# A change to a kernel

A Trainium2 kernel in Tile. Each change is traced through the code before it is run; then its result is given, and at the end why.

## The inputs

From the reference program:

~~~python
D_MODEL = 1024
BATCH = 1
SEQ = 1024
DEPTH = 2
HEAD_DIM = 64
ROT_DIM = HEAD_DIM // 4
ROPE_THETA = 500000.0
A_HEADS = (D_MODEL // 2) // (2 * HEAD_DIM)
B_HEADS = (D_MODEL // 2) // HEAD_DIM
KV_LORA = D_MODEL // 4
IDX_HEADS = 4
IDX_DIM = 64
TOPK_MAX = 256
QBLOCK = 128
C_WIDTH = D_MODEL // 2
CONV_W = 3
POOL_WINDOWS = (2, 4, 8, 16)
POOL_WIDTH = D_MODEL // 2
POOL_GROUP = POOL_WIDTH // len(POOL_WINDOWS)
MEM_LEN = 256
X_HEADS = 4
X_HEAD_DIM = D_MODEL // 8
D_FF = 4 * D_MODEL
EPS = 1e-6
N_EVEN = (DEPTH + 1) // 2
N_ODD = DEPTH // 2
EVEN_SPLITS = (A_HEADS * 2 * HEAD_DIM, A_HEADS * 2 * HEAD_DIM, A_HEADS * 2 * HEAD_DIM,
               B_HEADS * HEAD_DIM, KV_LORA, IDX_HEADS * IDX_DIM, IDX_DIM, IDX_HEADS)
EVEN_IN = sum(EVEN_SPLITS)
ODD_SPLITS = (C_WIDTH, C_WIDTH, C_WIDTH, POOL_WIDTH)
ODD_IN = sum(ODD_SPLITS)
kernel_name = 'hybrid_diff_dsa_conv_pool_trunk'
~~~

The reference program's inputs, by name, type and shape:

~~~text
x: float32 [1, 1024, 1024]
mem: float32 [1, 256, 1024]
positions: int32 [1, 1024]
g_mix: float32 [2, 1024]
g_xattn: float32 [2, 1024]
g_mem: float32 [2, 1024]
g_mlp: float32 [2, 1024]
wq_x: float32 [2, 1024, 512]
wkv_x: float32 [2, 1024, 1024]
gq_x: float32 [2, 128]
gk_x: float32 [2, 128]
wo_x: float32 [2, 512, 1024]
w_up: float32 [2, 1024, 4096]
w_down: float32 [2, 4096, 1024]
w_in_e: float32 [1, 1024, 2628]
gq_a: float32 [1, 64]
gk_a: float32 [1, 64]
lam_q1: float32 [1, 64]
lam_k1: float32 [1, 64]
lam_q2: float32 [1, 64]
lam_k2: float32 [1, 64]
g_sub_a: float32 [1, 128]
g_kv_b: float32 [1, 256]
w_kv_up_b: float32 [1, 256, 1024]
gq_b: float32 [1, 64]
gk_b: float32 [1, 64]
g_kidx: float32 [1, 64]
w_out_e: float32 [1, 1024, 1024]
w_in_o: float32 [1, 1024, 2048]
conv_w: float32 [1, 3, 512]
w_pool: float32 [1, 4, 128, 128]
pool_scale: float32 [1, 512]
w_out_o: float32 [1, 1024, 1024]
~~~

## The kernel

This version passes the check below. Parts that the changes do not touch are left out, as marked.

~~~python
from contextlib import ExitStack
import numpy as np
import concourse.bass as bass
import concourse.tile as tile
from concourse import mybir
from concourse.masks import make_identity
F32 = mybir.dt.float32
F32R = mybir.dt.float32r
BF = mybir.dt.bfloat16
I32 = mybir.dt.int32
AF = mybir.ActivationFunctionType
ALU = mybir.AluOpType
# ... lines 13 to 15 left out
P = 128
D = 1024
S = 1024
NC = D // P
NT = S // P
HW_ = 512
EPS = 1e-6
TOPK = 256
NEG = -1e30
# ... lines 25 to 27 left out
EXT = [max(256, (t + 1) * P) for t in range(NT)]
EOFF = [sum(EXT[:t]) for t in range(NT + 1)]
SOFF = [sum(EXT[2:t]) for t in range(2, NT + 1)]
def drain(gen):
    for _ in gen:
        pass
def weave(side, filler, each=None):
    owed = 0.0
    for want in side:
        owed += want if each is None else each
        while owed > 0:
            v = next(filler, None)
            if v is None:
                break
            owed -= v
def body(tc, x, mem, positions, g_mix, g_xattn, g_mem, g_mlp, wq_x, wkv_x, gq_x, gk_x,
         wo_x, w_up, w_down, w_in_e, gq_a, gk_a, lam_q1, lam_k1, lam_q2, lam_k2,
         g_sub_a, g_kv_b, w_kv_up_b, gq_b, gk_b, g_kidx, w_out_e, w_in_o, conv_w,
# ... lines 46 to 48 left out
    V = nc.vector
    G = nc.gpsimd
    dbg = dbg or {}
    def tap(name, ap):
        if name in dbg:
            nc.gpsimd.dma_start(dbg[name], ap)
    top = ExitStack()
    def pool(name, space=None, st=top, bufs=1, **kw):
        if space is not None:
            kw["space"] = space
        return st.enter_context(tc.tile_pool(name=name, bufs=bufs, **kw))
    cp = pool("const")
    dr = pool("dram", DRAM)
    auxp = pool("aux")
    def aux(name, dt=F32):
        return auxp.tile([P, 1040], dt, name=name, tag="aux", bufs=8)
    nc.scalar.preload_act_table_set("natural_log_exp_and_others")
    ident = cp.tile([P, P], F32, name="ident")
    make_identity(nc, ident)
    ones_d = cp.tile([P, P], F32, name="ones_d")
    G.memset(ones_d, 1.0 / D)
    ones_h = cp.tile([P, P], F32, name="ones_h")
    G.memset(ones_h, 1.0 / P)
    epst = cp.tile([P, 1], F32, name="epst")
    G.memset(epst, EPS)
    grow = cp.tile([P, P], F32, name="grow")
    G.memset(grow, 0.0)
    gat = {}
    row = 0
    for nm, ap in (("g_mix", g_mix), ("g_xattn", g_xattn), ("g_mem", g_mem), ("g_mlp", g_mlp),
                   ("conv_w", conv_w.rearrange("o i c -> (o i) c")), ("pool_scale", pool_scale),
# ... lines 80 to 86 stand in the diff
    def gc(nm, i):
        j = gat[nm] + i
        return gcol[:, j:j + 1]
    def split(src, H, L, scale=None, E=None):
        if scale is None:
            act(H, src, AF.Copy)
            (E or V).tensor_sub(L, src, H.bitcast(F32))
        else:
            act(H, src, AF.Copy, scale=scale)
            V.scalar_tensor_tensor(L, src, scale, H.bitcast(F32), op0=ALU.mult, op1=ALU.subtract)
    def zero(o, like):
        V.tensor_scalar(o, like, BIG, 0.0, op0=ALU.is_gt, op1=ALU.mult)
    def mm3(ps, a, b, first, last):
        (aH, aL), (bH, bL) = a, b
        nc.tensor.matmul(ps, aH, bH, start=first, stop=False)
        nc.tensor.matmul(ps, aH, bL, start=False, stop=False)
        nc.tensor.matmul(ps, aL, bH, start=False, stop=last)
    def newton(o, v, y, t, eps):
        V.scalar_tensor_tensor(t, v, eps, y, op0=ALU.add, op1=ALU.mult)
        V.scalar_tensor_tensor(t, t, -0.5, y, op0=ALU.mult, op1=ALU.mult)
        V.scalar_tensor_tensor(o, t, 1.5, y, op0=ALU.add, op1=ALU.mult)
    def rsqrt(o, ms, y, t, scale=1.0):
        if scale != 1.0:
            V.tensor_scalar(ms, ms, scale, None, op0=ALU.mult)
        act(y, ms, AF.Ln, bias=epst)
        act(y, y, AF.Exp, scale=-0.5)
        newton(o, ms, y, t, EPS)
    xTd = dr.tile([NC, P, S], F32, name="xTd")
    qkvd = dr.tile([S, 8, 3, P], F32, name="qkvd")
    mkvd = dr.tile([2, 2, P, 1024], F32, name="mkvd")
    def mk_w(st, n):
        wp = pool("wp", st=st, reuse_waits="tile")
        def wunit(src, a, b, name, E=None, HL=None):
            raw = wp.tile([P, 1024], F32, name=name + "r", tag="wr", bufs=2)
            nc.sync.dma_start(raw[:, :a * b].rearrange("p (a b) -> p a b", a=a), src)
            if HL is None:
                HL = (wp.tile([P, 1024], F32R, name=name + "h", tag="wh", bufs=n),
                      wp.tile([P, 1024], F32R, name=name + "l", tag="wl", bufs=n))
            H, L = HL
            split(raw[:, :a * b], H[:, :a * b], L[:, :a * b], E=E)
            return (H[:, :a * b].rearrange("p (a b) -> p a b", a=a),
                    L[:, :a * b].rearrange("p (a b) -> p a b", a=a))
        return wunit
    def kcols(w, c0, n):
        return w.rearrange("(c p) n -> p c n", p=P)[:, :, c0:c0 + n]
    att = ExitStack()
    ap_ = pool("att", st=att)
    bias = ap_.tile([P, EOFF[NT]], BF, name="bias")
    fq = ap_.tile([P, NT, 16], F32, name="fq")
# ... lines 136 to 144 stand in the diff
                    channel_multiplier=1)
    G.memset(tri[:, P:], NEG)
    V.tensor_copy(bias[:, 0:256], tri)
    G.memset(bias[:, 256:384], 0.0)
    V.tensor_copy(bias[:, 384:512], tri[:, :P])
    p1 = ExitStack()
    lp = pool("p1", st=p1)
    opp = pool("op1", st=p1)
    psp = pool("ps1", PSUM, st=p1)
    wunit = mk_w(p1, 4)
    def mm(name):
        return psp.tile([P, 512], F32, name=name, tag="mm", bufs=8)
    def op(name):
        return opp.tile([P, HW_], F32R, name=name, tag="op", bufs=32)
    def tmp(name, dt=F32):
# ... lines 160 to 173 stand in the diff
    ssq = sm("ssq", [P, NT])
    r = sm("r", [P, NT])
    r16 = sm("r16", [P, NT])
    ry = sm("ry", [P, NT])
    rt = sm("rt", [P, NT])
    xg = [[None] * NC for _ in range(2)]
    def prep_x(hf):
        for c in range(NC):
            ps = mm("xtp")
            for i in range(4):
                nc.tensor.transpose(ps[:, i * P:(i + 1) * P], xs[4 * hf + i][:, c * P:(c + 1) * P], ident)
            H, L = op("xgH"), op("xgL")
            split(ps, H, L, gc("g_mix", c))
            xg[hf][c] = (H, L)
            xc = tmp("xc")
            if c % 2:
                V.tensor_copy(xc, ps)
# ... lines 191 to 197 stand in the diff
            act(jk, xs[t][:, :D], AF.Square, accum_out=ssq[:, t:t + 1])
# ... lines 199 to 206 stand in the diff
    nc.scalar.dma_start(posi, positions.rearrange("o (t p) -> p (o t)", p=P))
    posf = sm("posf", [P, NT])
    V.tensor_copy(posf, posi)
    ang = lp.tile([P, NT, 8], F32, name="ang", tag="qky", bufs=4)
    for i in range(8):
        V.tensor_scalar(ang[:, :, i], posf, INV[i], None, op0=ALU.mult)
    nn = lp.tile([P, NT, 8], F32, name="nn", tag="qky", bufs=4)
    rr = lp.tile([P, NT, 8], F32, name="rr", tag="qky", bufs=4)
    c1, c2 = 6.25, 17.0 / 512.0
    rest = 2 * np.pi - c1 - c2
    c3 = float(np.round(rest * 2 ** 22) / 2 ** 22)
    c4 = float(np.float32(rest - c3))
    MAGIC = 12582912.0
    V.tensor_scalar(nn, ang, float(1 / (2 * np.pi)), None, op0=ALU.mult)
    V.tensor_scalar(nn, nn, MAGIC, None, op0=ALU.add)
    V.tensor_scalar(nn, nn, MAGIC, None, op0=ALU.subtract)
    for cc, src in ((c1, ang), (c2, rr), (c3, rr), (c4, rr)):
        V.scalar_tensor_tensor(rr, nn, -cc, src, op0=ALU.mult, op1=ALU.add)
    V.tensor_scalar(rr, rr, 0.5, None, op0=ALU.mult)
    r2 = lp.tile([P, NT, 8], F32, name="r2", tag="qky", bufs=4)
    V.tensor_mul(r2, rr, rr)
    def horner(o, cs):
        V.tensor_scalar(o, r2, cs[-1], cs[-2], op0=ALU.mult, op1=ALU.add)
        for cc in cs[-3::-1]:
            V.tensor_mul(o, o, r2)
            V.tensor_scalar(o, o, cc, None, op0=ALU.add)
    fac = [1.0]
    for i in range(1, 16):
        fac.append(fac[-1] * i)
# ... lines 236 to 238 left out
    V.scalar_tensor_tensor(sinT, nn, 2.0, rr, op0=ALU.mult, op1=ALU.mult)
    V.scalar_tensor_tensor(cosT, nn, -2.0, nn, op0=ALU.mult, op1=ALU.mult)
    V.tensor_scalar(cosT, cosT, 1.0, None, op0=ALU.add)
    def grow_bc(ap, n, nm, **kw):
        t_ = lp.tile([P, n], F32, name=nm, **kw)
        nc.scalar.dma_start(t_, ap.to_broadcast([P, n]))
        return t_
    gqa = grow_bc(gq_a, 64, "gqa")
    gka = grow_bc(gk_a, 64, "gka")
    gqb = grow_bc(gq_b, 64, "gqb")
    gkb = grow_bc(gk_b, 64, "gkb")
    gki = grow_bc(g_kidx, 64, "gki")
    l1 = grow_bc(lam_q1, 64, "l1", tag="qky", bufs=4)
    l2 = grow_bc(lam_k1, 64, "l2", tag="qky", bufs=4)
    l3 = grow_bc(lam_q2, 64, "l3", tag="qky", bufs=4)
    l4 = grow_bc(lam_k2, 64, "l4", tag="qky", bufs=4)
    le = sm("le", [P, 2])
    V.tensor_mul(l1, l1, l2)
    V.tensor_mul(l3, l3, l4)
    V.tensor_reduce(le[:, 0:1], l1, axis=AX.X, op=ALU.add)
    V.tensor_reduce(le[:, 1:2], l3, axis=AX.X, op=ALU.add)
# ... lines 260 to 299 stand in the diff
    kiT = aux("kiT", F32R)
    def idx_fin(hf):
        sl = slice(4 * hf, 4 * hf + 4)
        kiv = idxs[:, sl, 256:320]
        ksq = tmp("ksq")[:, :256].rearrange("p (a b) -> p a b", a=4)
        act(ksq, kiv, AF.Square)
        V.tensor_reduce(ki_ms[:, sl], ksq, axis=AX.X, op=ALU.add)
        rsqrt(kf[:, sl], ki_ms[:, sl], ry[:, sl], rt[:, sl], 1.0 / 64)
        V.tensor_mul(kiv, kiv, kf[:, sl, None].to_broadcast([P, 4, 64]))
        V.tensor_mul(kiv, kiv, gki[:, None, :].to_broadcast([P, 4, 64]))
        rope(V, idxs[:, sl, :320].rearrange("p t (h e) -> p t h e", e=64), 4 * hf, 4, 5, "i")
        act(kis[:, sl, :64], kiv, AF.Copy)
        V.tensor_sub(kis[:, sl, 64:], kiv, kis[:, sl, :64].bitcast(F32))
    def kit(hf):
        ps = mm("kitp")
# ... lines 315 to 329 stand in the diff
    NS = NT - 2
    cnt = sm("cnt", [P, NS])
    krow = sm("krow", [P, NS])
    sgn = sm("sgn", [P, NS])
    kext = sm("kext", [P, NS])
    bits = lp.tile([P, NS], I32, name="bits")
    cand = lp.tile([P, NS], I32, name="cand")
    keep = lp.tile([P, NS], I32, name="keep")
    need = sm("need", [P, NS])
    xthr = sm("xthr", [P, NS])
    G.memset(bits, 0)
    for i in range(NS):
        G.memset(kext[:, i:i + 1], float(EXT[i + 2] - TOPK + 1 - TOPK))
    def jnk():
        return lp.tile([P, 1024], BF, name="junk", tag="junk", bufs=1)
    DV = [i for i in range(NS) if i % 2]
    AC = [i for i in range(NS) if i % 2 == 0]
    COL = {i: k for k, i in enumerate(DV + AC)}
    ND = len(DV)
    jact = lp.tile([P, 896], BF, name="jact")
    kact = sm("kact", [P, NS])
    def topk():
        qTs = {}
        def q_prep(t):
            qs = lp.tile([P, 4, 192], F32R, name="qis", tag="qis", bufs=2)
            qv = idxs[:, t, :256].rearrange("p (h e) -> p h e", h=4)
            act(qs[:, :, 0:64], qv, AF.Copy)
            V.tensor_sub(qs[:, :, 64:128], qv, qs[:, :, 0:64].bitcast(F32))
            act(qs[:, :, 128:192], qv, AF.Copy)
            qTs[t] = (qs, aux("qiT", F32R))
        def q_tr(t):
            qs, qT = qTs[t]
            for j in range(2):
                ps = mm("qitp")
# ... lines 364 to 367 left out
                else:
                    act(qT[:, j * 512:(j + 1) * 512], ps, AF.Copy)
        q_prep(2)
        q_prep(3)
        yield 1.
        kit(1)
        q_tr(2)
        yield 1.
        for t in range(2, NT):
            i = t - 2
            qs, qT = qTs[t]
            ext = EXT[t]
            for k0 in range(0, ext, 512):
                kn = min(512, ext - k0)
                m0 = min(k0, ext - 256) if kn < 256 else k0
                mn = max(kn, 256)
                dst = iview(t)[:, k0:k0 + kn]
                for h in range(4):
                    ps = mm("isc")
# ... lines 387 to 389 left out
                    rl = tmp("rl")
                    act(rl[:, :kn], ps[:, k0 - m0:k0 - m0 + kn], AF.Relu)
                    wi = idxs[:, t, 320 + h:321 + h]
                    if h == 0:
                        V.tensor_scalar(dst, rl[:, :kn], wi, None, op0=ALU.mult)
                    else:
                        V.scalar_tensor_tensor(dst, rl[:, :kn], wi, dst, op0=ALU.mult, op1=ALU.add)
                    if h == 1 and k0 == 0:
# ... lines 398 to 401 left out
                    yield 0.6
            dg = iview(t)[:, t * P:(t + 1) * P]
            G.affine_select(dg, dg, pattern=[[-1, P]], compare_op=ALU.is_ge, fill=-BIG / 3, base=0,
                            channel_multiplier=1)
        tap("isc", isc)
        yield 1.
        for i in range(NS):
            c = COL[i]
            V.tensor_scalar(jnk()[:, :EXT[i + 2]], iview(i + 2), 0.0, None, op0=ALU.is_ge, op1=ALU.add,
                            accum_out=cnt[:, c:c + 1])
            G.memset(kext[:, c:c + 1], float(EXT[i + 2] - 2 * TOPK + 1))
            G.memset(kact[:, c:c + 1], float(EXT[i + 2] + 1))
            yield 1.
        V.tensor_scalar(sgn, cnt, float(TOPK), None, op0=ALU.is_lt)
        V.tensor_mul(krow, sgn, kext)
        V.tensor_scalar(krow, krow, float(TOPK), None, op0=ALU.add)
        V.tensor_scalar(sgn, sgn, -2.0, 1.0, op0=ALU.mult, op1=ALU.add)
        V.scalar_tensor_tensor(kact, krow, -2.0, kact, op0=ALU.mult, op1=ALU.add)
        for i in range(NS):
            c = COL[i]
            E = G if i % 2 else V
            E.tensor_scalar(iview(i + 2), iview(i + 2), sgn[:, c:c + 1], 1.0, op0=ALU.mult, op1=ALU.mult)
            yield 0.6
        for b in range(30, -1, -1):
            V.tensor_scalar(cand, bits, 1 << b, None, op0=ALU.bitwise_or)
            cf_ = cand.bitcast(F32)
            for i in AC:
                c = COL[i]
                act(jact[:, :EXT[i + 2]], iview(i + 2), AF.Sign, scale=-1.0, bias=cf_[:, c:c + 1],
                    accum_out=cnt[:, c:c + 1])
            for i in DV:
                c = COL[i]
                V.tensor_scalar(jnk()[:, :EXT[i + 2]], iview(i + 2), cf_[:, c:c + 1], None,
                                op0=ALU.is_ge, op1=ALU.add, accum_out=cnt[:, c:c + 1])
            yield 4.2
            V.tensor_tensor(keep[:, :ND], cnt[:, :ND], krow[:, :ND], op=ALU.is_ge)
            V.tensor_tensor(keep[:, ND:], cnt[:, ND:], kact[:, ND:], op=ALU.is_le)
            V.copy_predicated(bits, keep, cand)
        thr = bits.bitcast(F32)
        for i in AC:
            c = COL[i]
            t = i + 2
            ext = EXT[t]
            far = aux("far")[:, :ext]
            V.tensor_scalar(far, iview(t), thr[:, c:c + 1], BIG, op0=ALU.is_lt, op1=ALU.mult)
            V.tensor_tensor_reduce(far, far, iview(t), op0=ALU.add, op1=ALU.min, scale=1.0, scalar=BIG,
                                   accum_out=xthr[:, c:c + 1])
            yield 1.5
        V.tensor_copy(xthr[:, :ND], thr[:, :ND])
        V.tensor_mul(xthr, xthr, sgn)
        for i in range(NS):
            t = i + 2
            c = COL[i]
            ext = EXT[t]
            v = iview(t)
            E = G if i % 2 else V
            E.tensor_scalar(v, v, sgn[:, c:c + 1], 1.0, op0=ALU.mult, op1=ALU.mult)
            yield 0.6
        for i in range(NS):
            t = i + 2
            c = COL[i]
# ... lines 463 to 480 stand in the diff
        return lambda E: [wunit(kcols(w_in_e[0], c0, 256)[:, 4 * i:4 * i + 4, :], 4, 256, name, E) for i in range(2)]
    def proj(w, name, evac):
        for t in range(NT):
            hf, i = divmod(t, 4)
            sl = slice(i * P, (i + 1) * P)
            ps = mm(name)[:, :256]
            for c in range(NC):
                H, L = xg[hf][c]
                wH, wL = w[c // 4]
                mm3(ps, (H[:, sl], L[:, sl]), (wH[:, c % 4, :], wL[:, c % 4, :]), c == 0, c == NC - 1)
            evac(ps, t)
            yield 2.6
    my = sm("my", [P, NT, 4])
    mt = sm("mt", [P, NT, 4])
    mf = sm("mf", [P, NT, 4])
    def qk_block(mmf, g, j, tabs, h0, scl):
        def run(w):
            ms = lp.tile([P, NT, 4], F32, name="msq", tag="msq", bufs=2)
# ... lines 499 to 508 stand in the diff
                rope(G, y[:, None, :, :], t, 1, 4, "q")
                nc.sync.dma_start(qkvd[t * P:(t + 1) * P, h0 // 2:h0 // 2 + 2, j, :],
                                    y.rearrange("p (a b) e -> p a (b e)", a=2))
# ... lines 512 to 539 stand in the diff
        todo = []
        def ck_tr():
            t, ck = todo.pop(0)
            ps2 = mm("cktp")
            for j in range(2):
                nc.tensor.transpose(ps2[:, j * P:(j + 1) * P], ck[:, j * P:(j + 1) * P], ident)
            for j in range(2):
# ... lines 547 to 569 stand in the diff
            for t in range(NT):
                sl = slice(t * P, (t + 1) * P)
                ps = mm("pkv")[:, :256]
                for j in range(2):
                    mm3(ps, (ckT[j][0][:, sl], ckT[j][1][:, sl]), tuple(z[:, c0:c0 + 256] for z in kvw[j]),
                        j == 0, j == 1)
                evac(ps, t)
                yield 0.65
        return f
    mnat = []
    def mem_load():
        for i in range(2):
            mt_ = aux(f"mem{i}")
            nc.sync.dma_start(mt_[:, :D], mem[0, i * P:(i + 1) * P, :])
            act(jnk(), mt_[:, :D], AF.Square, accum_out=cms[:, i:i + 1])
            mnat.append(mt_)
        rsqrt(cf[:, 0:2], cms[:, 0:2], cy[:, 0:2], ct[:, 0:2], 1.0 / D)
        for i in range(2):
            V.tensor_scalar(mnat[i][:, :D], mnat[i][:, :D], cf[:, i:i + 1], None, op0=ALU.mult)
    mos = [[], []]
    def mem_tr(l):
        mo = mos[l]
        big = [(aux("mH", F32R), aux("mL", F32R)) for _ in range(2)]
        for c in range(0, NC, 2):
            ps = mm("memtp")
            for d_ in range(2):
                for i in range(2):
                    nc.tensor.transpose(ps[:, (2 * d_ + i) * P:(2 * d_ + i + 1) * P],
                                        mnat[i][:, (c + d_) * P:(c + d_ + 1) * P], ident)
            H, L = big[c // 4]
            for d_ in range(2):
                s_ = slice(256 * d_, 256 * d_ + 256)
                o_ = slice(256 * ((c + d_) % 4), 256 * ((c + d_) % 4) + 256)
                split(ps[:, s_], H[:, o_], L[:, o_], gc("g_mem", l * NC + c + d_))
                mo.append((H[:, o_], L[:, o_]))
    def w_mk(l, h):
        return lambda E: wunit(kcols(wkv_x[l], h * P, P), NC, P, "wk", E)
    def w_mv(l, n):
        return lambda E: [wunit(kcols(wkv_x[l], 512 + n * 256, 256)[:, 4 * i:4 * i + 4, :], 4, 256, "wv", E)
                          for i in range(2)]
    mtail = []
# ... lines 611 to 617 stand in the diff
            for c in range(NC):
                mm3(ps, (w[0][:, c, :], w[1][:, c, :]), mo[c], c == 0, c == NC - 1)
            kk = lp.tile([P, 256], F32, name="mkk", tag="qky", bufs=4)
            sq = lp.tile([P, 256], F32, name="mks", tag="qky", bufs=4)
            act(kk, ps, AF.Copy)
            act(sq, ps, AF.Square)
            def tail():
                pm = mm("mkm")[:, :256]
                nc.tensor.matmul(pm, ones_h, sq, start=True, stop=True)
                y = tmp("mky")[:, :256]
                t2 = tmp("mkt")[:, :256]
                rsqrt(sq, pm, y, t2)
                V.scalar_tensor_tensor(kk, kk, gc("gk_x", l), sq, op0=ALU.mult, op1=ALU.mult)
                nc.sync.dma_start(mkvd[l, 0, :, h * 256:(h + 1) * 256], kk)
            while mtail:
                mtail.pop(0)()
            mtail.append(tail)
            yield 2.6
        return run
    def mv_block(l, n):
        def run(w):
            while mtail:
                mtail.pop(0)()
            if n == 1 and l == 0:
                mem_tr(1)
            mo = mos[l]
            for i in range(2):
                ps = mm("mv")[:, :256]
                for c in range(NC):
                    H, L = mo[c]
                    sl = slice(i * P, (i + 1) * P)
                    mm3(ps, (H[:, sl], L[:, sl]), (w[c // 4][0][:, c % 4, :], w[c // 4][1][:, c % 4, :]),
                        c == 0, c == NC - 1)
                vv = tmp("mvv")[:, :256]
                act(vv, ps, AF.Copy)
                nc.sync.dma_start(mkvd[l, 1, :, i * 512 + n * 256:i * 512 + (n + 1) * 256], vv)
                yield 2.6
        return run
    QT = [(fq, 0.125), (nfq, -0.125)]
# ... lines 657 to 697 stand in the diff
    p2 = ExitStack()
    up = pool("p2", st=p2, reuse_waits="tile")
    psp2 = pool("ps2", PSUM, st=p2, reuse_waits="tile")
    def pm2(name):
        return psp2.tile([P, 512], F32, name=name, tag="mm", bufs=4)
# ... lines 703 to 708 stand in the diff
    pairs_ = iter([(u, pr) for u in range(8) for pr in range(4)])
    def load():
        u, pr = next(pairs_, (None, None))
        if u is not None:
            tk = up.tile([P, 2, 3, P], F32, name="tok", tag="tok", bufs=3)
            nc.sync.dma_start(tk.rearrange("p t j e -> p t (j e)"),
                              qkvd[pr * 256:(pr + 1) * 256, u].rearrange("(t p) j e -> p t (j e)", p=P))
            toks.append(tk)
    load()
    load()
    def prep(u):
        U = units[u] = {}
        U["kq"] = [up.tile([P, 2, S], F32R, name=nm, tag=nm, bufs=2) for nm in ("kqH", "kqL")]
        U["v"] = up.tile([P, NT, 2, P], F32R, name="v", tag="v", bufs=2)
        vH, vL = [U["v"][:, :, i, :] if u < 4 else U["v"][:, :, :, 64 * i:64 * i + 64] for i in range(2)]
        for pr in range(4):
            tk = toks.pop(0)
            load()
            kv = tk[:, :, 1, :].rearrange("p t (h e) -> p t h e", h=2)
            G.tensor_mul(kv, kv, fk[:, 2 * pr:2 * pr + 2, 2 * u:2 * u + 2][:, :, :, None].to_broadcast([P, 2, 2, 64]))
            vv = tk[:, :, 2, :] if u < 4 else tk[:, :, 2, :].rearrange("p t (h e) -> p t h e", h=2)
            ts_ = slice(2 * pr, 2 * pr + 2)
            act(vH[:, ts_], vv, AF.Copy)
            G.tensor_sub(vL[:, ts_], vv, vH[:, ts_].bitcast(F32))
            yield
# ... lines 734 to 738 left out
            yield
    steps = [(u, t) for u in range(8) for t in (range(NT) if u < 7 else (6, 7, 4, 5, 2, 3, 0, 1))]
    st_ = {}
    def scores(i):
        u, t = steps[i]
        ext = EXT[t]
        T = st_[i] = dict(p=[])
        for nm in ("mx", "nb", "su"):
            T[nm] = up.tile([P, 2], F32, name=nm, tag=nm, bufs=4)
        kq = units[u]["kq"]
        T["p"] = [up.tile([P, 1024], F32, name="p", tag="p", bufs=9) for c in range(2)]
        mx2 = up.tile([P, 2], F32, name="mx2", tag="mx2", bufs=2) if ext > 512 else None
        for k0 in range(0, ext, 512):
            kn = min(512, ext - k0)
            ps = psp2.tile([P, 2, 512], F32, name="lg", tag="lg", bufs=2)
            for n, (a, b) in enumerate(((0, 0), (0, 1), (1, 0))):
                for c in range(2):
                    cs = slice(64 * c, 64 * c + 64)
                    nc.tensor.matmul(ps[:, c, :kn], kq[a][cs, 1, t * P:t * P + P], kq[b][cs, 0, k0:k0 + kn],
                                     start=n == 0, stop=n == 2)
            m0 = EOFF[t] + k0 if u >= 4 else S - t * P + k0
            mask = (bias if u >= 4 else caus)[:, m0:m0 + kn]
            for c in range(2):
                V.tensor_tensor_reduce(T["p"][c][:, k0:k0 + kn], ps[:, c, :kn], mask, op0=ALU.add, op1=ALU.max,
                                       scale=1.0, scalar=-3e38, accum_out=(mx2 if k0 else T["mx"])[:, c:c + 1])
# ... lines 764 to 766 left out
    def exps(i):
        u, t = steps[i]
        T, ext = st_[i], EXT[t]
        for c in range(2):
            hd = 2 * u + c
            act(T["p"][c][:, :ext], T["p"][c][:, :ext], AF.Exp, bias=T["nb"][:, c:c + 1], scale=fq[:, t, hd:hd + 1],
                accum_out=T["su"][:, c:c + 1])
    def norms(i):
        u, t = steps[i]
        T, ext = st_[i], EXT[t]
        ri = T["su"]
        p0, p1_ = T["p"]
        if u < 4:
            dg = DG.setdefault((u, t // 2), None) if t % 2 else up.tile([P, 2, P], F32, name="dg", tag="dg", bufs=3)
# ... lines 781 to 783 left out
            G.tensor_scalar(dg[:, t % 2, :], ident, ri[:, 0:1], ri[:, 0:1], op0=ALU.mult, op1=ALU.mult)
# ... lines 785 to 793 left out
    def combine(i):
        u, t = steps[i]
        T, ext = st_[i], EXT[t]
# ... lines 797 to 815 left out
        ps = pm2("ptp")
# ... lines 817 to 821 left out
    def values(i):
# ... lines 823 to 847 left out
        if isA:
            scr = up.tile([P, 3, 256], F32, name="scr", tag="scr", bufs=2)
            sq, y, t2 = scr[:, 0, :], scr[:, 1, :], scr[:, 2, :]
# ... lines 851 to 866 left out
    drain(prep(0))
# ... lines 868 to 883 left out
        for h, k0 in gs[:nh_]:
# ... lines 885 to 889 left out
        for h, k0 in gs[nh_:]:
# ... lines 891 to 900 left out
    wunit = mk_w(top, 4)
# ... lines 902 to 905 left out
    def mm(name):
        return psp3.tile([P, 512], F32, name=name, tag="mm", bufs=8)
    def op(name):
        return opp3.tile([P, HW_], F32R, name=name, tag="op", bufs=32)
    def tmp(name, dt=F32):
        return lp3.tile([P, 512], dt, name=name, tag="tmp", bufs=6)
# ... lines 912 to 915 left out
    class Stage:
# ... lines 917 to 921 left out
        def chunk(self, hf, c):
            src = xT[c][:, hs[hf]]
            H, L = op("xgH"), op("xgL")
# ... lines 925 to 929 left out
            else:
                sq = tmp("sq")
# ... lines 932 to 967 left out
    def mix_split(hf, c):
        H, L = op("mxH"), op("mxL")
# ... lines 970 to 980 left out
    for c, _ in enumerate(wout(0)):
        mix_split(1, c)
        x_load(1, c)
    drain(wout(1))
    for c in range(NC):
        tap(f"xa{c}", xT[c])
    def cross(l, s, nxt):
        ph = ExitStack()
        xp_ = pool(f"cross{l}", st=ph)
        scale = float(P) ** -0.5
# ... lines 991 to 997 left out
        def queries():
# ... lines 999 to 1008 left out
            for hf in range(2):
                for h in range(4):
# ... lines 1011 to 1014 left out
                    HL = aux("qHL", F32R)
                    q = tmp("q")
                    V.tensor_mul(q, ps, rb)
                    sq = tmp("qsq")
# ... lines 1019 to 1026 left out
        def soft(hf):
            prs = {}
            PT = {}
            def A(t):
# ... lines 1031 to 1034 left out
                for hp in range(2):
                    ps = mm("xlg")
                    for i in range(2):
                        h = 2 * hp + i
                        H, L = qn[hf][h]
# ... lines 1040 to 1046 left out
                for hp in range(2):
                    pr = op("xp").bitcast(F32)
                    for i in range(2):
                        h = 2 * hp + i
                        act(pr[:, i * 256:(i + 1) * 256], lgs[hp][:, i * 256:(i + 1) * 256], AF.Exp,
                            bias=mx[:, h:h + 1], scale=scale, accum_out=su[:, h:h + 1])
                    prs[t].append(pr)
                V.reciprocal(su, su)
                for hp in range(2):
                    pv = prs[t][hp].rearrange("p (h k) -> p h k", h=2)
# ... lines 1057 to 1097 left out
        for _ in range(5):
            next(Q)
        weave(soft(0), Q)
        drain(Q)
# ... lines 1102 to 1104 left out
        drain(W)
        ph.close()
        drain(wo(1))
    def pairs(ngroup, first, nxt, last=None):
# ... lines 1109 to 1124 left out
    def mlp(l, s, nxt):
        def first(g):
            w = [wunit(kcols(w_up[l], g * 256 + i * P, P), NC, P, "wu") for i in range(2)]
            ops = [[None, None], [None, None]]
            for hf in range(2):
                for i in range(2):
# ... lines 1131 to 1136 left out
                    HL = aux("uHL", F32R)
# ... lines 1138 to 1151 left out
    G.iota(rec, pattern=[[1, 16]], base=1, channel_multiplier=0, allow_small_or_imprecise_dtypes=True)
# ... lines 1153 to 1158 left out
        for hf in range(2):
# ... lines 1160 to 1163 left out
    def conv_chunk(j):
# ... lines 1165 to 1169 left out
        def e2(hf, ps):
            sl = u[:, 16 + hf * 512:528 + hf * 512]
# ... lines 1172 to 1177 left out
        def e3(hf, ps):
# ... lines 1179 to 1186 left out
            HL = aux("cHL", F32R)
# ... lines 1188 to 1191 left out
    def pool_chunk(g):
# ... lines 1193 to 1202 left out
        for st in range(g + 1):
            sh = 1 << st
# ... lines 1205 to 1216 left out
        for hf in range(2):
            HL = aux("pHL", F32R)
# ... lines 1219 to 1247 left out
        ps = mm("fin")
# ... lines 1249 to 1260 left out
def kernel(**inputs):
# ... lines 1262 to 1265 left out
    for name in _INS:
        a = np.ascontiguousarray(inputs[name])
        arrays[f"in_{name}_dram"] = a
        args.append(nc.dram_tensor(f"in_{name}_dram", a.shape, mybir.dt.from_np(a.dtype), kind="ExternalInput").ap())
    args.append(nc.dram_tensor("out_0_dram", (1, S, D), F32, kind="ExternalOutput").ap())
# ... lines 1271 to 1274 left out
~~~

## The check

Each version is built for the chip and then run in the instruction-level simulator with its race detector on. The run must end, and the outputs must be finite and agree with the reference within bounds. A version can fail by a data race, a semaphore race, a deadlock, NaN or inf, wrong values, a read of memory that it has not written, or a refusal by the build. The simulator fills memory that was never written with NaN and refuses most reads of bytes that still belong to an earlier tile. Tile gives a tile its slot at its first write; tiles of one tag take their slots in the order in which the code first writes them, while other ready work may be reordered; a deadlock over slots is found when the kernel is built. The race detector takes semaphore waits and drains, with what follows from them, as order. Queue order serves between TensorE's matmuls and transposes, except in the row-tile case below; on another engine it does not order a compute instruction's write after an earlier compute instruction's read, whatever the distance. It also counts as data races, when nothing orders them, two engines on one PSUM bank and 32-partition quadrant, reads included; two matmuls from different row tiles of one tiling mode into one bank and quadrant; and two Pool instructions in which different Q7 cores both read or both write the same 16 partitions, the cores being counted from each operand's start partition. A wait on an engine's compute instruction covers its earlier compute instructions. Most reads of SBUF or PSUM bytes last written under another tensor's name are refused, padding included.

## Change 1, to the kernel above

~~~diff
--- before.py
+++ after.py
@@ -80,7 +80,7 @@
                    ("gq_x", gq_x), ("gk_x", gk_x), ("g_kv_b", g_kv_b), ("g_sub_a", g_sub_a)):
         v = ap.rearrange("l (c p) -> (l c) p", p=P)
         n = v.shape[0]
-        nc.gpsimd.dma_start(grow[row:row + n, :], v)
+        (nc.gpsimd if len(gat) % 2 else nc.scalar).dma_start(grow[row:row + n, :], v)
         gat[nm] = row
         row += n
     gcol = cp.tile([P, P], F32, name="gcol")
@@ -136,9 +136,6 @@
     nfq = ap_.tile([P, NT, 16], F32, name="nfq")
     fk = ap_.tile([P, NT, 16], F32, name="fk")
     lam = ap_.tile([P, 1], F32, name="lam")
-    gsub = ap_.tile([P, 1], F32, name="gsub")
-    eps_1 = ap_.tile([P, P], F32, name="eps_1")
-    G.memset(eps_1, EPS)
     tri = ap_.tile([P, 256], BF, name="tri")
     G.memset(tri, 0.0)
     G.affine_select(tri[:, :P], tri[:, :P], pattern=[[-1, P]], compare_op=ALU.is_ge, fill=NEG, base=0,
@@ -160,14 +157,19 @@
         return lp.tile([P, 512], dt, name=name, tag="tmp", bufs=4)
     def sm(name, shape):
         return lp.tile(shape, F32, name=name, tag=name)
-    xs = []
-    for t in range(NT):
-        xt = aux(f"x{t}")
-        nc.sync.dma_start(xt[:, :D], x[0, t * P:(t + 1) * P, :])
-        xs.append(xt)
-        if t == 3:
-            widx = [wunit(kcols(w_in_e[0], 2304, 324)[:, k0:k1, :], k1 - k0, 324, "wi", V)
-                    for k0, k1 in ((0, 3), (3, 6), (6, 8))]
+    xs = [aux(f"x{t}") for t in range(NT)]
+    def x_in(t, a, b):
+        nc.sync.dma_start(xs[t][:, a:b], x[0, t * P:(t + 1) * P, a:b])
+    widx = []
+    def widx_in(k0, k1):
+        widx.append(wunit(kcols(w_in_e[0], 2304, 324)[:, k0:k1, :], k1 - k0, 324, "wi", V))
+    for t in range(4):
+        x_in(t, 0, HW_)
+    widx_in(0, 3)
+    for t in range(4):
+        x_in(t, HW_, D)
+    widx_in(3, 6)
+    widx_in(6, 8)
     pg = mm("pg")
     nc.tensor.transpose(pg[:, :P], grow, ident)
     V.tensor_copy(gcol, pg[:, :P])
@@ -191,7 +193,7 @@
             else:
                 act(xc, ps, AF.Copy)
             nc.sync.dma_start(xTd[c, :, hf * HW_:(hf + 1) * HW_], xc)
-            yield 0.5
+            yield 0.9
     def stat_x(hf):
         for t in range(4 * hf, 4 * hf + 4):
             jk = lp.tile([P, 1024], BF, name="junk", tag="junk", bufs=1)
@@ -199,8 +201,42 @@
         sl = slice(4 * hf, 4 * hf + 4)
         rsqrt(r[:, sl], ssq[:, sl], ry[:, sl], rt[:, sl], 1.0 / D)
         V.tensor_scalar(r16[:, sl], r[:, sl], 1.0 / 16.0, None, op0=ALU.mult)
-    drain(prep_x(0))
-    stat_x(0)
+    idxs = lp.tile([P, NT, 324], F32, name="idxs")
+    def idx_proj(hf, prep):
+        ps = [mm("pidx") for _ in range(4)]
+        for c in range(NC):
+            next(prep)
+            H, L = xg[hf][c]
+            wH, wL = widx[c // 3]
+            for i in range(4):
+                sl = slice(i * P, (i + 1) * P)
+                mm3(ps[i][:, :324], (H[:, sl], L[:, sl]), (wH[:, c % 3, :], wL[:, c % 3, :]), c == 0, c == NC - 1)
+            yield 2.5
+        stat_x(hf)
+        for i in range(4):
+            t = 4 * hf + i
+            act(idxs[:, t, :320], ps[i][:, :320], AF.Copy, scale=r[:, t:t + 1])
+            act(idxs[:, t, 320:324], ps[i][:, 320:324], AF.Copy, scale=r16[:, t:t + 1])
+    drain(idx_proj(0, prep_x(0)))
+    for t in range(4, NT):
+        x_in(t, 0, D)
+    def rope(E, v, t0, nt, nh, tag):
+        co = cosT[:, t0:t0 + nt, None, :].to_broadcast([P, nt, nh, 8])
+        si = sinT[:, t0:t0 + nt, None, :].to_broadcast([P, nt, nh, 8])
+        a, b = v[:, :, :, 0:8], v[:, :, :, 8:16]
+        sh = [P, nt, nh, 8]
+        n = nt * nh * 8
+        if n > 64:
+            ts_ = [tmp("rp")[:, :n] for i in range(4)]
+        else:
+            ts_ = [lp.tile([P, n], F32, name=f"rp{i}", tag=f"rp{i}", bufs=2) for i in range(4)]
+        ts_ = [z.rearrange("p (a b c) -> p a b c", a=nt, b=nh) for z in ts_]
+        E.tensor_mul(ts_[0], a, co)
+        E.tensor_mul(ts_[1], b, si)
+        E.tensor_mul(ts_[2], b, co)
+        E.tensor_mul(ts_[3], a, si)
+        E.tensor_sub(a, ts_[0], ts_[1])
+        E.tensor_add(b, ts_[2], ts_[3])
     cosT = lp.tile([P, NT, 8], F32, name="cosT")
     sinT = lp.tile([P, NT, 8], F32, name="sinT")
     posi = lp.tile([P, NT], I32, name="posi")
@@ -260,40 +296,6 @@
     act(le, le, AF.Exp)
     V.tensor_sub(lam, le[:, 0:1], le[:, 1:2])
     V.tensor_scalar(lam, lam, LAM_INIT, -1.0, op0=ALU.add, op1=ALU.mult)
-    def rope(E, v, t0, nt, nh, tag):
-        co = cosT[:, t0:t0 + nt, None, :].to_broadcast([P, nt, nh, 8])
-        si = sinT[:, t0:t0 + nt, None, :].to_broadcast([P, nt, nh, 8])
-        a, b = v[:, :, :, 0:8], v[:, :, :, 8:16]
-        sh = [P, nt, nh, 8]
-        n = nt * nh * 8
-        if n > 64:
-            ts_ = [tmp("rp")[:, :n] for i in range(4)]
-        else:
-            ts_ = [lp.tile([P, n], F32, name=f"rp{i}", tag=f"rp{i}", bufs=2) for i in range(4)]
-        ts_ = [z.rearrange("p (a b c) -> p a b c", a=nt, b=nh) for z in ts_]
-        E.tensor_mul(ts_[0], a, co)
-        E.tensor_mul(ts_[1], b, si)
-        E.tensor_mul(ts_[2], b, co)
-        E.tensor_mul(ts_[3], a, si)
-        E.tensor_sub(a, ts_[0], ts_[1])
-        E.tensor_add(b, ts_[2], ts_[3])
-    idxs = lp.tile([P, NT, 324], F32, name="idxs")
-    def idx_proj(ts_):
-        for t in ts_:
-            ps = mm("pidx")
-            hf, i = divmod(t, 4)
-            sl = slice(i * P, (i + 1) * P)
-            for c in range(NC):
-                H, L = xg[hf][c]
-                wH, wL = widx[c // 3]
-                mm3(ps[:, :324], (H[:, sl], L[:, sl]), (wH[:, c % 3, :], wL[:, c % 3, :]), c == 0, c == NC - 1)
-            act(idxs[:, t, :320], ps[:, :320], AF.Copy, scale=r[:, t:t + 1])
-            act(idxs[:, t, 320:324], ps[:, 320:324], AF.Copy, scale=r16[:, t:t + 1])
-            yield 3.3
-    px = prep_x(1)
-    next(px)
-    weave(px, idx_proj(range(4)), 1.65)
-    stat_x(1)
     ki_ms = sm("kms", [P, NT])
     kf = sm("kf", [P, NT])
     kis = aux("kis", F32R)[:, :1024].rearrange("p (t e) -> p t e", t=NT)
@@ -315,15 +317,7 @@
         for i in range(4):
             nc.tensor.transpose(ps[:, i * P:(i + 1) * P], kis[:, 4 * hf + i, :].bitcast(F32), ident)
         V.tensor_copy(kiT[:, hf * 512:(hf + 1) * 512], ps)
-    ip = idx_proj(range(4, 8))
-    next(ip)
     idx_fin(0)
-    next(ip)
-    next(ip)
-    kit(0)
-    next(ip)
-    idx_fin(1)
-    tap("idxs", idxs)
     isc = lp.tile([P, SOFF[-1]], F32, name="isc")
     def iview(t):
         return isc[:, SOFF[t - 2]:SOFF[t - 2] + EXT[t]]
@@ -463,18 +457,17 @@
             ext = EXT[t]
             v = iview(t)
             th = xthr[:, c:c + 1]
-            gt = aux("gt")[:, :ext]
             eq = aux("eq")[:, :ext]
             cu = aux("cu")[:, :ext]
-            V.tensor_scalar(gt, v, th, None, op0=ALU.is_gt, op1=ALU.add, accum_out=cnt[:, c:c + 1])
+            V.tensor_scalar(jnk()[:, :ext], v, th, None, op0=ALU.is_gt, op1=ALU.add, accum_out=cnt[:, c:c + 1])
             V.tensor_scalar(eq, v, th, None, op0=ALU.is_equal)
             V.tensor_tensor_scan(cu, eq, eq, 0.0, op0=ALU.add, op1=ALU.bypass)
             yield 1.5
             V.tensor_scalar(need[:, c:c + 1], cnt[:, c:c + 1], -1.0, float(TOPK), op0=ALU.mult, op1=ALU.add)
             V.scalar_tensor_tensor(eq, cu, need[:, c:c + 1], eq, op0=ALU.is_le, op1=ALU.mult)
-            V.scalar_tensor_tensor(gt, gt, -1.0, eq, op0=ALU.add, op1=ALU.add)
+            V.scalar_tensor_tensor(eq, v, th, eq, op0=ALU.is_gt, op1=ALU.add)
             yield 1.5
-            act(bias[:, EOFF[t]:EOFF[t] + ext], gt, AF.Copy, scale=-NEG)
+            G.tensor_scalar(bias[:, EOFF[t]:EOFF[t] + ext], eq, -1.0, -NEG, op0=ALU.add, op1=ALU.mult)
             yield 0.5
         tap("bias", bias)
     def w_in(c0, name):
@@ -499,10 +492,7 @@
             def evac(ps, t):
                 pv = ps.rearrange("p (h e) -> p h e", h=4)
                 sq = lp.tile([P, 4, 64], F32, name="sq", tag="sq", bufs=2)
-                if scl:
-                    act(sq, pv, AF.Square, scale=r[:, t:t + 1])
-                else:
-                    act(sq, pv, AF.Square)
+                act(sq, pv, AF.Square, scale=scl[:, t:t + 1])
                 y = lp.tile([P, 4, 64], F32, name="qky", tag="qky", bufs=4)
                 V.tensor_mul(y, pv, g[:, None, :].to_broadcast([P, 4, 64]))
                 V.tensor_reduce(ms[:, t, :], sq, axis=AX.X, op=ALU.add)
@@ -512,28 +502,22 @@
             yield from mmf(w, evac)
             rsqrt(mf, ms, my, mt, 1.0 / 64)
             for tab, k in tabs:
-                if scl:
-                    V.scalar_tensor_tensor(tab[:, :, h0:h0 + 4], mf, k, r[:, :, None].to_broadcast([P, NT, 4]),
-                                           op0=ALU.mult, op1=ALU.mult)
-                else:
-                    V.tensor_scalar(tab[:, :, h0:h0 + 4], mf, k, None, op0=ALU.mult)
+                V.scalar_tensor_tensor(tab[:, :, h0:h0 + 4], mf, k, scl[:, :, None].to_broadcast([P, NT, 4]),
+                                       op0=ALU.mult, op1=ALU.mult)
         return run
     def v_block(mmf, u0, scl):
         def run(w):
             def evac(ps, t):
                 y = lp.tile([P, 256], F32, name="vy", tag="qky", bufs=4)
-                if scl:
-                    act(y, ps, AF.Copy, scale=r[:, t:t + 1])
-                else:
-                    act(y, ps, AF.Copy)
+                act(y, ps, AF.Copy, scale=scl[:, t:t + 1])
                 nc.sync.dma_start(qkvd[t * P:(t + 1) * P, u0:u0 + 2, 2, :],
                                     y.rearrange("p (a b) -> p a b", a=2))
             yield from mmf(w, evac)
         return run
     cms = sm("cms", [P, NT])
     cf = sm("cf", [P, NT])
-    cy = sm("cy", [P, NT])
-    ct = sm("ct", [P, NT])
+    cy, ct = ry, rt
+    ckr = sm("ckr", [P, NT])
     ckT = []
     def ck_block(w):
         ckT.extend([(aux(f"ckH{i}", F32R), aux(f"ckL{i}", F32R)) for i in range(2)])
@@ -547,23 +531,23 @@
                 split(ps2[:, j * P:(j + 1) * P], ckT[j][0][:, t * P:(t + 1) * P],
                       ckT[j][1][:, t * P:(t + 1) * P], gc("g_kv_b", j))
         def evac(ps, t):
-            ck = lp.tile([P, 256], F32, name="ck", tag="ck", bufs=2)
-            act(ck, ps, AF.Copy, scale=r[:, t:t + 1])
+            ck = lp.tile([P, 256], F32, name="ck", tag="ck", bufs=3)
+            act(ck, ps, AF.Copy)
             jk = lp.tile([P, 256], F32, name="ckj", tag="sq", bufs=2)
-            act(jk, ck, AF.Square, accum_out=cms[:, t:t + 1])
-            sl = slice(t, t + 1)
-            rsqrt(cf[:, sl], cms[:, sl], cy[:, sl], ct[:, sl], 1.0 / 256)
-            V.tensor_scalar(ck, ck, cf[:, sl], None, op0=ALU.mult)
+            act(jk, ps, AF.Square, scale=r[:, t:t + 1], accum_out=cms[:, t:t + 1])
             todo.append((t, ck))
-            if t:
+            if len(todo) > 2:
                 ck_tr()
         yield from proj(w, "pck", evac)
-        ck_tr()
+        while todo:
+            ck_tr()
+        rsqrt(cf, cms, cy, ct, 1.0 / 256)
+        V.tensor_mul(ckr, cf, r)
     kvw = []
     def kv_load():
         for j in range(2):
             H, L = aux("kvH", F32R), aux("kvL", F32R)
-            wunit(w_kv_up_b[0, j * P:(j + 1) * P, :].rearrange("p (a n) -> p a n", a=1), 1, D, "kv", V, (H, L))
+            wunit(w_kv_up_b[0, j * P:(j + 1) * P, :].rearrange("p (a n) -> p a n", a=1), 1, D, "kv", G, (H, L))
             kvw.append((H, L))
     def kvproj(c0):
         def f(_, evac):
@@ -611,7 +595,6 @@
     def mk_block(l, h):
         def run(w):
             if h == 0 and l == 0:
-                mem_load()
                 mem_tr(0)
             mo = mos[l]
             ps = mm("mk")[:, :256]
@@ -657,41 +640,72 @@
     KT = [(fk, 1.0)]
     def pj(name):
         return lambda w, ev: proj(w, name, ev)
-    qa = [(w_in(u * 256, "qa"), qk_block(pj("pqa"), gqa, 0, QT, 4 * u, True)) for u in range(2)]
-    ka = [(w_in(512 + u * 256, "ka"), qk_block(pj("pka"), gka, 1, KT, 4 * u, True)) for u in range(2)]
-    va = [(w_in(1024 + u * 256, "va"), v_block(pj("pva"), 2 * u, True)) for u in range(2)]
-    qb = [(w_in(1536 + u * 256, "qb"), qk_block(pj("pqb"), gqb, 0, QT, 8 + 4 * u, True)) for u in range(2)]
+    va = [(w_in(1024 + u * 256, "va"), v_block(pj("pva"), 2 * u, r)) for u in range(2)]
+    qa = [(w_in(u * 256, "qa"), qk_block(pj("pqa"), gqa, 0, QT, 4 * u, r)) for u in range(2)]
+    ka = [(w_in(512 + u * 256, "ka"), qk_block(pj("pka"), gka, 1, KT, 4 * u, r)) for u in range(2)]
+    qb = [(w_in(1536 + u * 256, "qb"), qk_block(pj("pqb"), gqb, 0, QT, 8 + 4 * u, r)) for u in range(2)]
     ck = [(w_in(2048, "ck"), ck_block)]
     kvs = []
     for u in range(2):
-        kvs += [qk_block(kvproj(u * 256), gkb, 1, KT, 8 + 4 * u, False),
-                v_block(kvproj(512 + u * 256), 4 + 2 * u, False)]
+        kvs += [qk_block(kvproj(u * 256), gkb, 1, KT, 8 + 4 * u, ckr),
+                v_block(kvproj(512 + u * 256), 4 + 2 * u, ckr)]
     mems = []
     for l in range(2):
-        mems += [(w_mk(l, h), mk_block(l, h)) for h in range(4)]
-        mems += [(w_mv(l, n), mv_block(l, n)) for n in range(2)]
-    early = va + mems + ck + qa
-    late = ka + qb
+        mems += [(w_mk(l, h), mk_block(l, h), 1) for h in range(4)]
+        mems += [(w_mv(l, n), mv_block(l, n), 2) for n in range(2)]
     def all_blocks():
-        blocks = early + late
-        w = blocks[0][0](G)
-        for n, (_, run) in enumerate(blocks):
-            nw = blocks[n + 1][0](G if n + 1 < len(early) else V) if n + 1 < len(blocks) else None
-            yield from run(w)
-            if n == len(early) - 1:
-                yield None
-            w = nw
+        blocks = va + qa + ka + ck + qb
+        order, first, uses = [], [], {}
+        mi = iter(range(len(mems)))
+        for b in range(len(blocks)):
+            first.append(("b", b))
+            for t in range(NT):
+                order.append(("b", b))
+                if 1 <= b < 5 and t in (1, 3, 6):
+                    m = next(mi)
+                    first.append(("m", m))
+                    order += [("m", m)] * (mems[m][2])
+        size = {k: 2 if k[0] == "b" else mems[k[1]][2] for k in first}
+        left = {k: order.count(k) for k in first}
+        room = 4
+        w, gens = {}, {}
+        def ask():
+            nonlocal room
+            while first and size[first[0]] <= room:
+                k = first.pop(0)
+                room -= size[k]
+                w[k] = (blocks if k[0] == "b" else mems)[k[1]][0](G)
+        ask()
+        for k in order:
+            if k not in gens:
+                gens[k] = (blocks if k[0] == "b" else mems)[k[1]][1](w[k])
+            v = next(gens[k])
+            left[k] -= 1
+            if not left[k]:
+                drain(gens[k])
+                room += size[k]
+                ask()
+            if k == ("b", 5) and left[k] == 4:
+                kv_load()
+            if k[0] == "b" and k[1] >= 7:
+                weave(iter((v,)), kv, 1.4)
+            yield v
     def all_kv():
         for run in kvs:
             yield from run(None)
+    kv = all_kv()
     ab = all_blocks()
-    first = iter(lambda: next(ab), None)
-    weave(topk(), first)
-    drain(first)
-    kv_load()
-    weave((0.65 for _ in ab), all_kv())
-    while mtail:
-        mtail.pop(0)()
+    px = prep_x(1)
+    ip = idx_proj(1, px)
+    drain(ip)
+    kit(0)
+    next(ab)
+    mem_load()
+    idx_fin(1)
+    tap("idxs", idxs)
+    weave(topk(), ab)
+    drain(ab)
+    drain(kv)
     tap("fq", fq)
     tap("fk", fk)
     p1.close()
@@ -703,6 +717,9 @@
     caus = up.tile([P, S + 2 * P], BF, name="caus")
     G.memset(caus[:, :S], 0.0)
     V.tensor_copy(caus[:, S:], tri)
+    gsub = up.tile([P, 1], F32, name="gsub")
+    eps_1 = up.tile([P, P], F32, name="eps_1")
+    G.memset(eps_1, EPS)
     units = {}
     mix = []
     toks = []
~~~

### Trace

1. Hunks in order.
- Gains: every other `grow` load moves to `nc.scalar`; disjoint rows.
- `gsub`, `eps_1` leave pool `att` and reappear in `up` (last hunk).
- `xs` loads split by column halves; x4..x7 load later; `widx` takes three `wh`/`wl` slots of 4.
- `prep_x` yield weight.
- `idx_proj` holds four `mm` banks and pulls `prep_x` per chunk; `rope` and `idxs` move up; the old weave goes.
- `idx_fin(0)` stands alone; `kit(0)` and `idx_fin(1)` move to the end.
- Tail of `topk`: `gt` dropped, `jnk()` used, `bias` written by Pool.
- `qk_block`, `v_block` take `scl` as a tile; `cy, ct = ry, rt`; new `ckr`.
- `ck_block`: unnormalised `ck`, bufs 3, one `rsqrt` at the end.
- `kv_load` subtracts on Pool; `mem_load` leaves `mk_block`.
- New scheduler `all_blocks`; the `mtail` flush is removed.

2. `mm` banks in `idx_proj`: four `pidx` live plus `xtp` rotating over the other four; each `xtp` is freed by `split` and the `xc` copy. Each `pidx` group has its own bank, `start` at c == 0. `next(prep)` runs 8 times against 8 yields. `stat_x(hf)` writes `r`, `r16` before the scaled copies. `op`: 32 tiles for 32 slots, as `xg` needs.

3. `aux` (8 slots) at the start. First writes: x0..x3, x4..x7, then `kis` in `idx_fin(0)`, which needs a slot of x0..x3; their readers `prep_x(0)` and `stat_x(0)` are already written. After `drain(ip)` all x are released. `kit(0)` writes `kiT`. `mem_load` writes mem0, mem1. Live: kis, kiT, mem0, mem1.

4. Is `cms` read unwritten? `mem_load` writes `cms[:, 0:2]` and reads those columns; scratch `ry`, `rt` is written by `rsqrt` before it is read. `ck_block` writes all eight columns, then `rsqrt(cf, cms, cy, ct, ...)`. `mem_load` has used `cf` long before. Closed by the eight `accum_out=cms[:, t:t + 1]`.

5. Scheduler counts. `blocks` = va0, va1, qa0, qa1, ka0, ka1, ck, qb0, qb1 (b0..b8). Blocks 1..4 with t in (1, 3, 6) take 12 mems; `mems` has 12. `first`: b0, b1, m0-2, b2, m3-5, b3, m6-8, b4, m9-11, b5.. With `room = 4`: b0, b1 asked; b0 done gives m0, m1; m0 done gives m2; m1 done leaves room 1; m2 done gives b2; b1 done gives m3 (room 1); m3 done gives m4 (size 2); m4 done gives m5; m5 done gives b3. Then b2 done: m6, m7; m6 done: m8; m8 done: b4; b3 done: m9; m9 done: m10; m10 done: m11; m11 done: b5; b4 done: b6; b5 done: b7; b6 done: b8. Every `w[k]` exists at first use, and never more than four units are live.

6. Weight slot order. Do new units wait on readers written later? `ask()` follows `drain(gens[k])`, so the freed unit's matmuls are already in program order. At the first `ask()`, `widx` readers ended in `drain(ip)`. If slots rotate strictly, the sequence is widx 0,1,2; b0 3,0; b1 1,2; m0 3, m1 0, m2 3, which is allocation number 10 and would map to slot 1, held by b1 whose later matmuls follow m2's use. Tile allocates from a free pool, where m0's slot is free; what `reuse_waits="tile"` alters is not printed.

7. `aux` peak. `topk` tracing: `q_prep(2)`, `q_prep(3)` make `qiT` tiles; `kit(1)` releases kis after the first yield. `mem_tr(0)` runs at m0, after b0 and two steps of b1, taking four slots (mH, mL twice). Filler weight before it: `next(ab)` takes one step, then 9 steps × 2.6 = 23.4. Side weight: 2, then score chunks at 0.6 per head: t = 2,3 one chunk, t = 4..7 two chunks, 10 chunks × 4 × 0.6 = 24. m0 is pulled once owed passes 23.4: 2 + 0.6n > 23.4 gives n = 36, the last head of t = 7, k0 = 0. Live then: kiT, mem0, mem1, qiT(7), possibly qiT(6) released: 4 + 4 = 8. It fits; further yields in the omitted lines would only delay the scores' end relative to m0, and those lines are left out.

8. `mem_tr(1)` runs at m5 (`n == 1 and l == 0`): mem0, mem1, four layer-0 tiles still read by m5 itself afterwards: `mem_tr(1)` comes first, then `mo = mos[0]` matmuls. Live: mem0, mem1, 4 old, plus 4 new = 10 against 8 slots? kiT and qiT are released by now (step 21+, weight above 50). The new tiles: big[0] H, L take slots 7 and 8, written at c = 0, 2. big[1] is written at c = 4, needing a ninth slot. mem0, mem1 are still read by the transposes at c = 6; those go to PSUM `memtp` tiles and do not depend on the split at c = 4, so both are released and big[1] takes their slots. These lines are unchanged, and kis/kiT are free, so the count resolves to 8.

9. Later `aux`. Layer-1 tiles die at m11 (in b4). Total filler to the end of b4: 40 + 16 steps × 2.6 ≈ 146. Side: 26 + 1 + 6 + 3.6 + 31 × 4.2 = 167 before `far`. `kv_load` at b5, left 4: 60 steps, 153: four slots. `ck_block` starts at step 65, pulled when owed passes 63 × 2.6 = 163.8, inside the bit loop; ckT takes four more: 8 live. kvH/kvL and ckT are released only by `kvproj`. That needs `ckr`, the rest of `ck_block`, and b7, b8 work, none of it reading `far` or `bias`. Tile may reorder ready work, and `aux` first writes: ckT[0], ckT[1] are first written at `ck_tr()` when `len(todo) > 2`, t = 2, step 67, pulled when owed passes 65 × 2.6 = 169. Side: 166.6 after the loop, first `far` written there, yield to 168.1, second `far` written, yield to 169.6 pulls step 67; ckT fills the slots. The third `far` must wait for all kv work.

10. Does that kv work depend on the stalled tail? No later `aux` write is needed by it. `cnt`, `xthr` belong to `topk` only, and the kv work does not use `jnk`; `tmp` and `qky` tiles are not held by the tail. The scheduler can defer the tail behind the kv blocks; no cycle appears, only lost overlap. This rests on reordering of ready work.

11. `mtail`: `mv_block` pops all tails; m10 follows m9, so the removed flush had nothing left. Held `kk`, `sq` in `qky` (4): m0 holds two, b1's `vy` rotate over two, m1 writes two before popping m0's tail; `vy` are freed by their DMAs. Fits.

12. Values. `ck` raw times gain, scaled by `ckr = cf·r`; `cms` uses `scale=r`. `kv` starts at b7, after b6's drain wrote `ckr`. Mask: (gt + eq − 1)·1e30 gives 0 or −1e30; Pool operands are SBUF. `gsub`'s writer is left out; it sits after the new allocation, since no printed earlier line names it.

13. Weighing. No certain fault. The riskiest place is the `aux` tag full at 8 while the third `far` waits; it closes because `kvproj` needs nothing from `topk`. A slot deadlock is the leading alternative. Forecast: a pass.

Verdict before the run: it passes the check (chance of passing: 60 in 100).

### Result

The version passed the check.

## Why change 1 passed

A near version deadlocked:

~~~text
DeadlockException: Deadlock detected!
Tile vah_527 (needed by I-529, InstActivation from kernel.py::92) is waiting for a slot of tag 'wh' of pool 'wp' (bufs=4); all of that tag's slots are held by vah_521, wih_134, wih_144, wih_150.
Tile var_537 (needed by I-538, InstDMACopy from kernel.py::121) is waiting for a slot of tag 'wr' of pool 'wp' (bufs=2); all of that tag's slots are held by var_525, var_531.
Tile xtp_699 (needed by I-700, InstMatmult from kernel.py::186) is waiting for a slot of tag 'mm' of pool 'ps1' (bufs=8); all of that tag's slots are held by pidx_671, pidx_672, pidx_673, pidx_674, pva_543, pva_571, pva_599, pva_627.
[cut]
~~~

From that version to this one:

~~~diff
--- before.py
+++ after.py
@@ -698,9 +698,8 @@
     px = prep_x(1)
     ip = idx_proj(1, px)
-    for _ in range(4):
-        next(ab)
-    mem_load()
     drain(ip)
     kit(0)
+    next(ab)
+    mem_load()
     idx_fin(1)
     tap("idxs", idxs)
~~~

The tightest place is the start of `all_blocks`. Its first `next(ab)` runs `ask()` with `room = 4`, which requests four weight units for va0 and va1. That count treats tag `wh` (bufs=4) as empty, but the three `widx` units hold three slots until `idx_proj(1, px)` has read them, the last unit at its final `mm3`. The line that keeps it right is `drain(ip)` standing before `next(ab)`.

The near version ran `next(ab)` four times before `drain(ip)`. `vah_521` took the one free `wh` slot, and `vah_527` waited behind `wih_134`, `wih_144` and `wih_150`. The four `pva` tiles each took an `mm` bank and could not finish, since chunks 4 to 7 read `w[c // 4]` with index 1, which is that second unit. `idx_proj` added four `pidx` tiles: 4 + 4 = 8 banks. `xtp_699` found none, so `prep_x(1)` gave no `xg` after its first chunk, the remaining `pidx` matmuls never ran, and `wih` was never released. The `wr` line follows from the stalled splits.

The rule comes from the message and the code: a slot returns only when every access to its tile is done, so for at least one of the tiles that hold the awaited tag's slots, the remaining readers must not need a slot that the waiting work keeps until it gets its own. Here four `pidx` leave four banks for `xtp`. Such a deadlock yields no program; this version on a chip is not run.

The trace in hindsight. Step 6 decided it: "`widx` readers ended in `drain(ip)`", with step 2's bank count. The last step ranked `aux` riskiest instead.

- Step 6: "m2 3" is false for a strict rotation; m2 is the tenth allocation and maps to slot 1, as the step then says.
- Step 7: "9 steps × 2.6 = 23.4", "last head of t = 7". After `next(ab)`, 7 + 2 = 9 steps is right, and 2 + 0.6 × 36 = 23.6 holds, but omitted lines decide the `qiT` count; it rested on them.
- Step 9: "166.6 after the loop" is false; 26 + 1 + 6 + 3.6 + 31 × 4.2 = 166.8, so the next two sums are 168.3 and 169.8, and step 67 is still pulled after the second `far`.

Steps 6, 10 and 12 rested on unseen lines or reordering; the pass settles those doubts for this build.

To carry over. When blocks that allocate from shared tags are interleaved by hand, check at each first allocation which earlier tiles still hold that tag's slots, and whether their remaining readers need a slot of another tag (here `mm` banks) that the waiting work already holds.
